# A change to a kernel

A Trainium2 kernel in raw Bass. Each change is traced through the code before it is run; then its result is given, and at the end why.

## The inputs

From the reference program:

~~~python
D_MODEL = 2048
BATCH = 1
SEQ = 1024
DEPTH = 1
GRID_W = 64
NA_HEADS = 8
NA_HEAD_DIM = 128
NA_WIDTH = NA_HEADS * NA_HEAD_DIM
NA_KR_MAX = 8
NA_KC = 16
ML_HEADS = 4
ML_QK_DIM = 128
ML_V_DIM = 256
ML_QK_WIDTH = ML_HEADS * ML_QK_DIM
ML_V_WIDTH = ML_HEADS * ML_V_DIM
ML_CHUNK = 64
CONV_W = 5
N_GATES = 4 * ML_HEADS
D_MIX = NA_WIDTH + ML_V_WIDTH
N_IN = 3 * NA_WIDTH + 2 * ML_QK_WIDTH + 2 * ML_V_WIDTH + N_GATES
IN_SPLITS = (NA_WIDTH, 2 * NA_WIDTH, 3 * NA_WIDTH,
             3 * NA_WIDTH + ML_QK_WIDTH,
             3 * NA_WIDTH + 2 * ML_QK_WIDTH,
             3 * NA_WIDTH + 2 * ML_QK_WIDTH + ML_V_WIDTH,
             3 * NA_WIDTH + 2 * ML_QK_WIDTH + 2 * ML_V_WIDTH)
N_EXPERTS = 16
CAPACITY_FACTOR = 2
D_EXPERT = 1024
EPS = 1e-6
kernel_name = 'hybrid_na_mlstm_ec_encoder'
_drawn_inputs = setup_inputs
def setup_inputs(seed: int = 0) -> dict:
    key = jax.random.key(seed)
    ks = jax.random.split(key, 16)
    f32 = jnp.float32
    def nrm(k, shape, scale):
        return jax.random.normal(k, shape, f32) * scale
    fb = jnp.linspace(3.0, 6.0, ML_HEADS, dtype=f32)
    zb = jnp.zeros((ML_HEADS,), f32)
    gate_base = jnp.concatenate([zb, fb, zb, fb])
    return {
        'x': nrm(ks[0], (BATCH, SEQ, D_MODEL), 1.0),
        'norm_mix_g': 1.0 + nrm(ks[1], (DEPTH, D_MODEL), 0.02),
        'w_in': nrm(ks[2], (DEPTH, D_MODEL, N_IN), D_MODEL ** -0.5),
        'b_gates': gate_base[None, :] + nrm(ks[3], (DEPTH, N_GATES), 0.1),
        'conv_w': nrm(ks[4], (DEPTH, CONV_W, 2 * ML_QK_WIDTH), CONV_W ** -0.5),
        'conv_b': nrm(ks[5], (DEPTH, 2 * ML_QK_WIDTH), 0.02),
        'na_rpb': nrm(ks[6], (DEPTH, NA_HEADS, 2 * NA_KR_MAX - 1, 2 * NA_KC - 1), 0.1),
        'na_norm_g': 1.0 + nrm(ks[7], (DEPTH, NA_WIDTH), 0.02),
        'ml_norm_g': 1.0 + nrm(ks[8], (DEPTH, ML_V_WIDTH), 0.02),
        'w_out': nrm(ks[9], (DEPTH, D_MIX, D_MODEL), D_MIX ** -0.5),
        'norm_ffn_g': 1.0 + nrm(ks[10], (DEPTH, D_MODEL), 0.02),
        'w_router': nrm(ks[11], (DEPTH, D_MODEL, N_EXPERTS), D_MODEL ** -0.5),
        'w_gate': nrm(ks[12], (DEPTH, N_EXPERTS, D_MODEL, D_EXPERT), D_MODEL ** -0.5),
        'w_up': nrm(ks[13], (DEPTH, N_EXPERTS, D_MODEL, D_EXPERT), D_MODEL ** -0.5),
        'w_down': nrm(ks[14], (DEPTH, N_EXPERTS, D_EXPERT, D_MODEL), D_EXPERT ** -0.5),
        'final_norm_g': 1.0 + nrm(ks[15], (D_MODEL,), 0.02),
    }
def setup_inputs(seed=0):
    import zlib
    import numpy as np
    out = dict(_drawn_inputs(seed))
    spreads = {}
    factors = {'conv_b': 6.63,
     'na_norm_g': 3.956,
     'ml_norm_g': 7.227,
     'norm_ffn_g': 4.26,
     'final_norm_g': 2.749}
    for name, (base, spread) in spreads.items():
        noise = np.random.default_rng([zlib.crc32(name.encode()), seed]).standard_normal(out[name].shape)
        drawn = base * np.exp(spread * noise) if base else spread * noise
        out[name] = __import__('jax').numpy.asarray(drawn.astype(out[name].dtype))
    for name, factor in factors.items():
        out[name] = (out[name] * factor).astype(out[name].dtype)
    return out
~~~

## The kernel

This version passes the check below. Parts that the changes do not touch are left out, as marked.

~~~python
import math
from contextlib import ExitStack
import numpy as np
import concourse.bass as bass
from concourse import mybir
from concourse.alu_op_type import AluOpType as ALU
F32 = mybir.dt.float32
F32R = mybir.dt.float32r
U32 = mybir.dt.uint32
ACT = mybir.ActivationFunctionType
AX = mybir.AxisListType
P = 128
SEQ, D = 1024, 2048
TT = SEQ // P
KD = D // P
NAH, HD = 8, 128
GW = 64
ROWS = SEQ // GW
KR, KC = 8, 16
MLH, DK, DV = 4, 128, 256
CONVW = 5
NE, CAP, DE = 16, 128, 1024
KE = DE // P
EPS = 1e-6
NEG = -1e30
BW = 512
BLK = 12
ROWBLK = 6
OBLK = 4
CPB = KD // 2
RING = 4
GWC = KD * 16 + 32
NBH = 6 * SEQ + 2 * (14 * GW + 9 * GW + 9 * GW + 5 * P) + 64
# ... lines 34 to 44 stand in the diff
        self.past = past or eng.wait_ge
    def enter(self, turn, per):
# ... lines 47 to 50 left out
    def settle(self):
        if self.turn is None:
            self.done += 1
            self.eng.wait_ge(self.sem, self.done)
        else:
            self.inside += 1
            self.past(self.sem, self.turn * self.per + (self.done + self.inside))
def trunk(nc, t):
    ctx = ExitStack()
    with ctx:
        def sb(name, shape, dt=F32, stack=None):
            return (stack or ctx).enter_context(nc.sbuf_tensor(name, shape, dt))
        def sem(name):
            return ctx.enter_context(nc.semaphore(name))
        ident = sb("ident", [P, P])
# ... lines 66 to 152 left out
        osq = sb("osq", [P, BW], F32, outp)
# ... lines 154 to 156 left out
        lgs.enter_context(nc.sbuf_tensor("under_gain_na", [P, 3 * ORING * BW + D], F32))
        lgT = sb("lgT", [NE, SEQ], F32, lgs)
        lgs.close()
        gq = ExitStack()
        gq.enter_context(nc.sbuf_tensor("under_t0", [P, 3 * RING * 1024 + 4 * BW], F32))
        qrows = sb("qrows", [P, 2, SEQ], F32, gq)
        gq.close()
        mlo = ExitStack()
        mlo.enter_context(nc.sbuf_tensor("under_stage", [P, 3 * RING * 1024 + 4 * BW], F32))
# ... lines 166 to 192 stand in the diff
        besti = sb("besti", [NE, CAP], U32, picks)
        bestf = sb("bestf", [NE, CAP], F32, picks)
# ... lines 195 to 206 stand in the diff
        S = {}
        for n in ("const_in ident_done raw0 raw1 raw2 raw3 xt0 xt1 xnat0 xnat1 xn_sq hT_hi hT_lo w_hi w_lo w_used "
# ... lines 209 to 212 left out
                  "bias_ready qk_done scored na_max exp_done transposed pt_evicted pv_done na_step na_out_done "
                  "na_saved ml0 ml1 hcols_ready kn_ready den_done fwd_out kn_out st_ready st_out wexp_done masked kw_done qkw_done "
# ... lines 215 to 221 stand in the diff
        rawsem = [S[f"raw{i}"] for i in range(4)]
        stsem = [S[f"st{i}"] for i in range(4)]
# ... lines 224 to 227 left out
        xasem = [S["xa0"], S["xa1"]]
        rxsem = xtsem + xasem
# ... lines 230 to 238 stand in the diff
        def flat2(a):
            return a.rearrange("p a b -> p (a b)")
        def by_chunk(bank):
            return bank.rearrange("p (k c) -> p k c", c=P)
        SC = [flat2(ps[:, 0:2, :]), flat2(ps[:, 2:4, :])]
        PTP = flat2(ps[:, 4:6, :])
# ... lines 245 to 256 stand in the diff
            if m >= 4:
                eng.wait_ge(S["w_used"], 7 * b + (m - 3))
            elif m < 3:
                eng.wait_ge(S["w_used"], 7 * b + (m - 2))
            else:
                eng.wait_ge(S["bank_ready"], 8 * b)
        def o_tiles(i):
            lo, hi = OGROUPS[i // OBLK]
            return range(lo, hi)
        def o_consumed(eng, q):
            i, k = q // KD, q % KD
            if k == KD - 1:
                eng.wait_ge(S["bank_ready"], 8 * BLK + 4 * i + 4)
            else:
                eng.wait_ge(S["w_used"], 7 * BLK + (KD - 1) * i + k + 1)
        block = ctx.enter_context(nc.Block())
        @block.sync
        def _(sp):
            def fetch(b, m):
                if not (isinstance(b, int) and b == 0 and m < 4):
                    sp.wait_ge(S["w_lo"], CPB * b + (m - 3))
                src = t["w_stream"][bass.ds(CPB * b + m, 1), :, :].rearrange("a p c -> (a p) c")
                sp.dma_start(raw[:, m % RING, :], src).then_inc(rawsem[m % RING], 16)
# ... lines 280 to 292 left out
            def fetch_out(q):
# ... lines 294 to 296 left out
                src = t["w_stream"][CPB * (BLK + i % OBLK) + k // 2, :, (k % 2) * BW:(k % 2 + 1) * BW]
                sp.dma_start(oraw[:, q % ORING, :], src).then_inc(rawsem[q % ORING], 16)
            def fetch_x(i):
# ... lines 300 to 303 left out
                lo, b = OGROUPS[i // OBLK][0], i % OBLK
                src = t["x"].rearrange("(n p) c -> p n c", p=P)[:, lo:lo + 4, b * BW:(b + 1) * BW]
                sp.dma_start(ox[:, i % 2, :, :], src).then_inc(oxinsem[i % 2], 16)
            def fetch_bias(i, hb):
                h = 2 * i + hb
                for r in range(2):
                    at = bass.AP(t["rpb_rep"].tensor, h * (15 * GW * 127) + ((1 - r) * GW * 127 + GW - 1),
# ... lines 311 to 355 left out
            def fetch_mix(i, p, wait=True, parts="OAB"):
                rows = bass.ds((2 * i + p) * P, P)
# ... lines 358 to 360 left out
                    sp.dma_start(mixO[p], t["rows"][rows, 2048:3072]).then_inc(xasem[p], 16)
                if "A" in parts:
                    if wait:
                        sp.wait_ge(S["asm_tr"], 8 * i + (4 * p - 6))
                    sp.dma_start(mixA[p], t["na"][rows, :]).then_inc(xasem[p], 16)
                if "B" in parts:
                    if wait:
                        sp.wait_ge(S["asm_tr"], 8 * i + (4 * p - 4))
                    sp.dma_start(mixB[p], t["ml"][rows, :]).then_inc(xasem[p], 16)
            for h in range(MLH):
                if h == MLH - 1:
                    sp.wait_ge(S["na_saved"], 16)
                    for p in range(2):
                        fetch_mix(0, p, wait=False, parts="OA")
# ... lines 375 to 378 left out
                sp.sem_inc(S["mh_free"], 1)
                if h + 2 < MLH:
                    fetch_ml(h + 2)
            for p in range(2):
                fetch_mix(0, p, wait=False, parts="B")
# ... lines 384 to 387 left out
            for i in range(OHB):
# ... lines 389 to 393 left out
            def fetch_x1(T):
                sp.dma_start(rx[:, T % 4, :], t["x1"][T * P:(T + 1) * P, :]).then_inc(rxsem[T % 4], 16)
            def store_normed(T):
                sp.wait_ge(S["r_norm"], T + 1)
                sp.dma_start(t["out"][T * P:(T + 1) * P, :], rh[:, T % 2, :]).then_inc(houtsem[T % 2], 16)
# ... lines 399 to 423 stand in the diff
            for T in range(TT):
                store_normed(T)
# ... lines 426 to 431 left out
        def _(pool):
            def past(s, v):
                pool.wait_ge(s, v)
                pool.sem_inc(S["pool_past"], 1)
            step = Steps(pool, S["pool_step"], past)
            pool.memset(ident[:, :], 0.0).then_inc(S["pool_step"], 1)
# ... lines 438 to 514 left out
            def prepare(i, hb, first):
# ... lines 516 to 524 left out
                for r in range(2):
                    rows = slice(r * GW, (r + 1) * GW)
# ... lines 527 to 552 left out
            pool.sem_inc(S["kw_done"], 1)
# ... lines 554 to 569 left out
            with pool.Fori(0, TT // 2) as i:
                for p in range(2):
                    past(xasem[p], 48 * i + 48)
                    pool.tensor_tensor(mixO[p], mixO[p], gain_ml[:, :], ALU.mult).then_inc(S["asm_gate"], 1)
                    pool.wait_ge(S["asm_mean"], 2 * i + (p + 1))
                    pool.tensor_tensor(rs[:, p, :], msq[:, p, :], half[:, 0:5], ALU.pow).then_inc(S["rs_done"], 1)
            for i in range(OHB):
                b = i % OBLK
                for j, n in enumerate(o_tiles(i)):
                    at = (slice(n * P, (n + 1) * P), slice(b * BW, (b + 1) * BW))
                    pool.wait_ge(S["o_x1"], 4 * i + j + 1)
                    pool.dma_start(t["x1"][at], ox[:, i % 2, j, :]).then_inc(ox1stsem[i % 2], 16)
                    pool.wait_ge(S["o_og"], 4 * i + j + 1)
                    pool.dma_start(t["h2"][at], og[:, j, :]).then_inc(stsem[j], 16)
            pool.wait_ge(S["rtok_mean"], 1)
            pool.tensor_tensor(rtok[:, :], rmean[:, :], half[:, :], ALU.pow).then_inc(S["rtok_done"], 1)
# ... lines 586 to 592 stand in the diff
                pool.wait_ge(m, 64 * OHB // 2)
# ... lines 594 to 627 stand in the diff
                    pool.tensor_tensor(rstd[:, p:p + 1], rsmall[:, 4 + p:5 + p], half[:, 0:1], ALU.pow).then_inc(S["r_rstd"], 1)
        @block.scalar
        def _(act):
            step = Steps(act, S["act_step"])
            def high(b, m):
                act.wait_ge(rawsem[m % RING], 32 * b + 16 * (m // RING + 1))
                if not (isinstance(b, int) and b == 0 and m < 4):
                    chunk_free(act, b, m)
                act.activation(whi[:, m % RING, :], raw[:, m % RING, :], ACT.Copy).then_inc(S["w_hi"], 1)
            def evict_rows(b, func=ACT.Copy):
                for n in range(8):
                    act.wait_ge(S["bank_ready"], 8 * b + (n + 1))
                    if not (isinstance(b, int) and b == 0 and n < 4):
# ... lines 641 to 645 left out
            act.activation(wg_hi[:, :], wg_raw[:, :], ACT.Copy).then_inc(S["wg_hi"], 1)
            for k in range(KD):
# ... lines 648 to 650 left out
                act.activation(a_hi[:, k, :], (t0, t1)[k % 2][:, :], ACT.Copy, scale=gmix[:, k:k + 1]).then_inc(S["hT_hi"], 1)
# ... lines 652 to 723 left out
            act.sem_inc(S["t_done"], 2)
            with act.Fori(0, MLH // 2) as i:
                for hb in range(2):
# ... lines 727 to 739 left out
                    for u in range(16):
# ... lines 741 to 745 left out
                        act.activation(inter[:, u % 2, :], ps[:, 6 + u % 2, 0:DV + 1], ACT.Copy,
                                       scale=hcols[:, hb, n, 2, d:d + 1]).then_inc(S["t_done"], 1)
# ... lines 748 to 792 left out
            def out_turned(i, j):
# ... lines 794 to 796 left out
                act.activation(ogT[:, :, j * P:(j + 1) * P], by_chunk(ps[:, 4 * (i % 2) + j, :]), ACT.Copy).then_inc(S["o_trout"], 1)
            for q in range(ORING, OHB * KD):
                out_high(q)
                i, k = q // KD - 1, q % KD - ORING + 1
                if i >= 0:
                    if 0 <= k < 4:
                        out_square(i, k)
                    elif 4 <= k < 8:
                        out_turned(i, k - 4)
            for j in range(4):
                out_square(OHB - 1, j)
            for j in range(4):
                out_turned(OHB - 1, j)
            act.wait_ge(S["smax"], 2)
            act.activation(affs[:, :, :], affs[:, :, :], ACT.Exp).then_inc(S["r_exp"], 1)
# ... lines 812 to 869 stand in the diff
                act.activation(squares[:, :], rx[:, p, :], ACT.Square, accum_out=rsmall[:, p:p + 1]).then_inc(S["r_sq"], 1)
            with act.Fori(0, TT // 4) as i:
# ... lines 872 to 874 left out
        def _(dve):
            step = Steps(dve, S["dve_step"])
            def low(b, m):
                dve.wait_ge(S["w_hi"], CPB * b + (m + 1))
                dve.tensor_tensor(wlo[:, m % RING, :], raw[:, m % RING, :], whi[:, m % RING, :].bitcast(F32), ALU.subtract)\
# ... lines 880 to 882 left out
            dve.tensor_tensor(wg_lo[:, :], wg_raw[:, :], wg_hi[:, :].bitcast(F32), ALU.subtract).then_inc(S["wg_done"], 1)
            for k in range(KD):
# ... lines 885 to 887 left out
                dve.scalar_tensor_tensor(out=a_lo[:, k, :], in0=(t0, t1)[k % 2][:, :], scalar=gmix[:, k:k + 1],
                                         in1=a_hi[:, k, :].bitcast(F32), op0=ALU.mult, op1=ALU.subtract).then_inc(S["hT_lo"], 1)
# ... lines 890 to 895 left out
            dve.tensor_scalar(meansq[:, :], meansq[:, :], 1.0 / D, EPS, ALU.mult, ALU.add).then_inc(S["meansq_done"], 1)
# ... lines 897 to 942 left out
            for r, way in ways:
# ... lines 944 to 946 left out
                at = 0 if way > 0 else 2
# ... lines 948 to 983 left out
            def feats_low(b, turn, turns, last):
                step.enter(turn, 2 * (CONVW - 1))
                for m in range(3, CPB):
                    low(b, m)
                    if m in (4, 6):
# ... lines 989 to 994 left out
                        for j in range(1, CONVW):
                            last_one = dve.scalar_tensor_tensor(out=t0[:, :], in0=t2[:, j:j + 1024], scalar=cw[:, q, j:j + 1],
# ... lines 997 to 1041 left out
            for q in range(4):
                src = ps[:, 4 + 2 * (q // 2):6 + 2 * (q // 2), :].rearrange("p a (n r) -> p (a n) r", r=P)
                src = src[:, :, 64 * (q % 2):64 * (q % 2) + 64].rearrange("p n (d h) -> p n d h", d=2)[:, :, :, 0:MLH]
# ... lines 1045 to 1116 left out
            def scale_mix(i, p):
# ... lines 1118 to 1125 left out
                for h in range(MLH):
                    at = slice(h * DV, (h + 1) * DV)
# ... lines 1128 to 1165 left out
            def out_logits(i):
                g, b = i // OBLK, i % OBLK
                dve.wait_ge(S["o_logit"], i + 1)
                at = lgT[:, g * BW:(g + 1) * BW]
# ... lines 1170 to 1184 left out
            dve.wait_ge(S["o_sq"], 4 * OHB)
            dve.tensor_reduce(out=rmean[:, :], in_=oss[:, :, :], axis=AX.X, op=ALU.add).then_inc(S["dve_step"], 1)
            step.settle()
            dve.tensor_scalar(rmean[:, :], rmean[:, :], 1.0 / D, EPS, ALU.mult, ALU.add).then_inc(S["rtok_mean"], 1)
# ... lines 1189 to 1192 left out
            dve.tensor_tensor(affs[:, :, :], lg, bc(rtok[:, :], NE), ALU.mult).then_inc(S["dve_step"], 1)
            step.settle()
            dve.tensor_reduce(out=smx[:, :], in_=affs[:, :, :], axis=AX.X, op=ALU.max).then_inc(S["smax"], 1)
            dve.wait_ge(S["smax"], 1)
            dve.tensor_tensor(affs[:, :, :], affs[:, :, :], bc(smx[:, :], NE), ALU.subtract).then_inc(S["smax"], 1)
            dve.wait_ge(S["r_exp"], 1)
            dve.tensor_reduce(out=smx[:, :], in_=affs[:, :, :], axis=AX.X, op=ALU.add).then_inc(S["dve_step"], 1)
# ... lines 1200 to 1202 left out
            dve.tensor_tensor(affs[:, :, :], affs[:, :, :], bc(smx[:, :], NE), ALU.mult).then_inc(S["affn"], 1)
            dve.wait_ge(S["aff_out"], 2)
            for r in range(TOPR):
                at = slice(8 * r, 8 * r + 8)
                dve.max(best[:, at], affT[:, :]).then_inc(S["dve_step"], 1)
                step.settle()
                dve.max_index(besti[:, at], best[:, at], affT[:, :]).then_inc(S["dve_step"], 1)
                step.settle()
                if r < TOPR - 1:
                    dve.match_replace(out=affT[:, :], in_to_replace=best[:, at], in_values=affT[:, :], imm_value=-1.0)\
                        .then_inc(S["dve_step"], 1)
                    step.settle()
            dve.tensor_copy(bestf[:, :], besti[:, :]).then_inc(S["affn"], 1)
# ... lines 1216 to 1267 stand in the diff
                dve.tensor_scalar(rsmall[:, 4 + p:5 + p], rsmall[:, p:p + 1], 1.0 / D, EPS, ALU.mult, ALU.add).then_inc(S["r_mean"], 1)
            def r_normal(i, p):
                dve.wait_ge(S["r_rstd"], 4 * i + (p + 1))
                dve.wait_ge(S["rh_free"], 4 * i + (p + 1))
                dve.scalar_tensor_tensor(out=rh[:, p % 2, :], in0=rx[:, p, :], scalar=rstd[:, p:p + 1], in1=gbc[:, :],
                                         op0=ALU.mult, op1=ALU.mult).then_inc(S["r_norm"], 1)
            with dve.Fori(0, TT // 4) as i:
# ... lines 1275 to 1278 left out
        def _(pe):
            def rows_block(b, src_hi, src_lo, first=False, bank_wait=True):
                for k in range(KD):
# ... lines 1282 to 1286 left out
                    hi = whi[:, m % RING, (k % 2) * BW:(k % 2 + 1) * BW]
                    lo = wlo[:, m % RING, (k % 2) * BW:(k % 2 + 1) * BW]
# ... lines 1289 to 1299 left out
            def feats_block(b, bank_wait=True):
                for k in range(KD):
# ... lines 1302 to 1304 left out
                    for g in range(4):
                        at = (k % 2) * BW + g * P
                        hi, lo = whi[:, m % RING, at:at + P], wlo[:, m % RING, at:at + P]
# ... lines 1308 to 1324 left out
            for k in range(KD):
                for w, a in ((wg_hi, a_hi), (wg_lo, a_hi), (wg_hi, a_lo)):
                    at = P * (k // 8) + 4 * (k % 8)
# ... lines 1328 to 1421 left out
            with pe.Fori(0, TT // 2) as i:
                for p in range(2):
                    T = 2 * i + p
                    pe.wait_ge(S["asm_scaled"], T + 1)
                    for g in range(4):
                        pe.wait_ge(S["mixT_lo"], 4 * T + (g + 1))
                        src = mixA[p] if g < 2 else mixB[p]
                        for j in range(4):
                            at = (4 * (g % 2) + j) * P
# ... lines 1431 to 1443 left out
            for i in range(OHB):
                for k in range(KD):
                    pe.wait_ge(S["w_lo"], CPB * BLK + KD * i + k + 1)
                    hi, lo = ohi[:, k % ORING, :], olo[:, k % ORING, :]
# ... lines 1448 to 1465 left out
            logits(OHB - 1)
            pe.wait_ge(S["o_lgout"], OHB)
            for n in range(TT):
                last = pe.transpose(ps[:, 6, n * NE:(n + 1) * NE], lgT[:, n * P:(n + 1) * P], ident[0:NE, 0:NE])
            last.then_inc(S["aff_tr"], 1)
            pe.wait_ge(S["affn"], 1)
            for n in range(TT):
                last = pe.transpose(ps[0:NE, n // 4, (n % 4) * P:(n % 4 + 1) * P], affs[:, n, :], ident[:, :])
                if n % 4 == 3:
                    last.then_inc(S["aff_tr"], 1)
            pe.wait_ge(S["aff_out"], 2)
            pe.wait_ge(S["affn"], 2)
# ... lines 1478 to 1546 stand in the diff
    "rpb_rep": (NAH, 15, GW, 127), "h2": (SEQ, D),
}
def kernel(x, norm_mix_g, w_in, b_gates, conv_w, conv_b, na_rpb, na_norm_g, ml_norm_g,
           w_out, norm_ffn_g, w_router, w_gate, w_up, w_down, final_norm_g):
# ... lines 1551 to 1554 left out
    w_mix = np.concatenate(cols_, axis=1).reshape(CPB, 2, P, BLK, BW).transpose(3, 0, 2, 1, 4)
    w_o = w_out[0].reshape(CPB, 2, P, OBLK, BW).transpose(3, 0, 2, 1, 4)
# ... lines 1557 to 1577 left out
~~~

## The check

Each version is built for the chip and then run in the instruction-level simulator with its race detector on. The run must end, and the outputs must be finite and agree with the reference within bounds. A version can fail by a data race, a semaphore race, a deadlock, NaN or inf, wrong values, a read of memory that it has not written, or a refusal by the build. The simulator fills memory that was never written with NaN and refuses most reads of bytes that still belong to an earlier tile. The race detector takes semaphore waits and drains, with what follows from them, as order. Queue order serves between TensorE's matmuls and transposes, except in the row-tile case below; on another engine it does not order a compute instruction's write after an earlier compute instruction's read, whatever the distance. It also counts as data races, when nothing orders them, two engines on one PSUM bank and 32-partition quadrant, reads included; two matmuls from different row tiles of one tiling mode into one bank and quadrant; and two Pool instructions in which different Q7 cores both read or both write the same 16 partitions, the cores being counted from each operand's start partition. A wait on an engine's compute instruction covers its earlier compute instructions. Most reads of SBUF or PSUM bytes last written under another tensor's name are refused, padding included.

## Change 1, to the kernel above

~~~diff
--- before.py
+++ after.py
@@ -34,11 +34,18 @@
 LNS = -0.5 * math.log(DK)
 GATEROW = (0, 64, 32, 96)
 TOPR = CAP // 8
-ERAW, ESPL = 24, 6
+ERING, EDEEP = 4, 10
 OGROUPS = ((0, 4), (4, 8))
 OHB = OBLK * len(OGROUPS)
 ORING = 4
-EPC = 2 * KD + 2 * KE
+PAIRS = [("gu", 0, k) for k in range(KD)]
+for _e in range(1, NE):
+    PAIRS += [("gu", _e, k) for k in range(KD)] + [("d", _e - 1, k) for k in range(KE)]
+PAIRS += [("d", NE - 1, k) for k in range(KE)]
+NP = len(PAIRS)
+ENDS = [(a == "gu" and k == KD - 1) or (a == "d" and k == KE - 1) for a, _, k in PAIRS]
+USED = [sum(not x for x in ENDS[:p + 1]) for p in range(NP)]
+LANDED = [sum(32 if PAIRS[q][0] == "gu" else 16 for q in range(p % EDEEP, p + 1, EDEEP)) for p in range(NP)]
 class Steps:
     def __init__(self, eng, sem, past=None):
         self.eng, self.sem, self.done, self.inside, self.turn, self.per = eng, sem, 0, 0, None, 0
@@ -166,27 +173,23 @@
         mh = sb("mh", [P, 2, TT, DV], F32, mlo)
         mlo.close()
         exps = ExitStack()
-        gbc = sb("gbc", [P, D], F32, exps)
         rsmall = sb("rsmall", [P, 8], F32, exps)
         gateT = sb("gateT", [P, NE], F32, exps)
         tokT = sb("tokT", [P, NE], U32, exps)
-        tokg = sb("tokg", [P, 1], U32, exps)
-        toks = sb("toks", [P, 1], U32, exps)
-        gcol = sb("gcol", [P, 1], F32, exps)
-        rcol = sb("rcol", [P, 1], F32, exps)
+        rcols = sb("rcols", [P, NE], F32, exps)
         smx = sb("smx", [P, TT], F32, exps)
         rmean = sb("rmean", [P, TT], F32, exps)
         rtok = sb("rtok", [P, TT], F32, exps)
         affs = sb("affs", [P, TT, NE], F32, exps)
-        sb("even_ehi", [P, 288], F32, exps)
-        ehi = sb("ehi", [P, ESPL, 1024], F32R, exps)
-        elo = sb("elo", [P, ESPL, 1024], F32R, exps)
+        sb("even_ehi", [P, 176], F32, exps)
+        ehi = sb("ehi", [P, ERING, D], F32R, exps)
+        elo = sb("elo", [P, ERING, D], F32R, exps)
         xg = sb("xg", [P, D], F32, exps)
         xh = sb("xh", [P, KD, P], F32R, exps)
         xl = sb("xl", [P, KD, P], F32R, exps)
         hact = sb("hact", [P, DE], F32, exps)
-        hh = sb("hh", [P, KE, P], F32R, exps)
-        hl = sb("hl", [P, KE, P], F32R, exps)
+        hh = sb("hh", [P, 2 * KE, P], F32R, exps)
+        hl = sb("hl", [P, 2 * KE, P], F32R, exps)
         picks = ExitStack()
         affT = sb("affT", [NE, SEQ], F32, picks)
         best = sb("best", [NE, CAP], F32, picks)
@@ -195,12 +198,13 @@
         picks.close()
         ey = sb("ey", [P, D], F32, exps)
         last = ExitStack()
-        eraw = sb("eraw", [P, ERAW, 1024], F32, last)
+        eraw = sb("eraw", [P, 2 * EDEEP, 1024], F32, last)
         last.close()
         last = ExitStack()
         rx = sb("rx", [P, 4, D], F32, last)
         squares = sb("squares", [P, D], F32, last)
         rh = sb("rh", [P, 2, D], F32, last)
+        gbc = sb("gbc", [P, D], F32, last)
         last.close()
         exps.close()
         ps = ctx.enter_context(nc.psum_tensor("ps", [P, 8, BW], F32))
@@ -215,7 +219,7 @@
                   "kv_done num_done xa0 xa1 rs_done asm_stats gain_in asm_gate asm_mean asm_scaled asm_tr mixT_hi mixT_lo "
                   "rc_in r_sq r_mean r_rstd r_norm rh_free smax r_exp affn aff_tr o_xin0 o_xin1 o_x1 o_og o_sq o_tr o_trout o_logit o_lgout o_x1st0 o_x1st1 rtok_mean rtok_done rtok_saved rcol_in "
                   "aff_out best_out e_hi e_lo e_used gu_ready silu2 hmul xtr x_hi x_lo htr h_hi "
-                  "h_lo y_ready y_out tokg_done toks_done gcol_done gathered scattered ey_free intr_done t_done "
+                  "h_lo y_ready y_out gathered scattered intr_done t_done "
                   "c_zeroed c_updated hs_done ml_head_done ml_saved mh_free ones_done gate_act gate_arg gate_out "
                   "gates_in h_out0 h_out1").split():
             S[n] = sem(n)
@@ -230,9 +234,9 @@
         oxinsem = [S["o_xin0"], S["o_xin1"]]
         ox1stsem = [S["o_x1st0"], S["o_x1st1"]]
         nqsem, nkvsem, nbsem, mlsem = ([S[n + "0"], S[n + "1"]] for n in ("nq", "nkv", "nb", "ml"))
-        ersem = rawsem + nqsem + nkvsem + nbsem + mlsem
+        ersem = rawsem + nqsem + nkvsem + nbsem
         RX0 = [16 * KD // 2] * 2 + [48 * (TT // 2)] * 2
-        ER0 = [32 * BLK + 16 * OHB * KD // RING] * RING + [16 * (NAH // 2)] * 2 + [32 * (NAH // 2)] * 4 + [80 * (MLH // 2)] * 2
+        ER0 = [32 * BLK + 16 * OHB * KD // RING] * RING + [16 * (NAH // 2)] * 2 + [32 * (NAH // 2)] * 4
         KEY0 = [0, 0, 0, 1, 2, 3, 4, 4]
         BROW = [7, 5, 3, 3, 3, 3, 3, 1]
         WIDE = [8 * GW, 8 * GW] + [9 * GW] * 4 + [8 * GW, 8 * GW]
@@ -245,12 +249,26 @@
         mixA = [t0[:, :], flat2(stage[:, 0:2, :])]
         mixB = [t2[:, 0:1024], rstd_bc[:, :]]
         mixO = [t1[:, :], flat2(stage[:, 2:4, :])]
-        def used(e, j):
-            if j in (30, 31):
-                return S["gu_ready"], e + 1
-            if j in (46, 47):
-                return S["y_ready"], 4 * e + 4
-            return S["e_used"], 44 * e + (j + 1 if j < 30 else j - 1)
+        def pair_used(eng, p):
+            e = PAIRS[p][1]
+            if not ENDS[p]:
+                eng.wait_ge(S["e_used"], USED[p])
+            elif PAIRS[p][0] == "gu":
+                eng.wait_ge(S["gu_ready"], e + 1)
+            else:
+                eng.wait_ge(S["y_ready"], 4 * e + 4)
+        def x_split(e):
+            return (hh, hl) if e == 0 else (xh, xl)
+        def x_bank(e, g):
+            return ps[:, g if e < 2 else (2, 3, 0, 1)[g], :]
+        def h_bank(e, g):
+            return ps[:, (4 if e == 0 else 0) + g, :]
+        def h_cols(e, g):
+            return slice(KE * (e % 2) + 4 * g, KE * (e % 2) + 4 * g + 4)
+        def gu_bank(e, c):
+            return ps[:, (4 if e == 0 else 0) + c, :]
+        def y_bank(e, c):
+            return ps[:, (0 if e == NE - 1 else 4) + c, :]
         def ml_unit(u):
             return (u // 2, 0) if u % 2 == 0 else (TT - 1 - u // 2, 1)
         def chunk_free(eng, b, m):
@@ -399,25 +417,21 @@
             def normed_free(T):
                 sp.wait_ge(houtsem[T % 2], 16 * (T // 2 + 1))
                 sp.sem_inc(S["rh_free"], 1)
-            def fetch_piece(e, j):
-                if not (isinstance(e, int) and e == 0 and j < ERAW):
-                    sp.wait_ge(S["e_lo"], EPC * e + (j - ERAW + 1))
-                k = j // 2 if j < 2 * KD else (j - 2 * KD) // 2
-                if j < 2 * KD:
-                    src = t[("w_gate", "w_up")[j % 2]][bass.ds(e, 1), k * P:(k + 1) * P, :]
+            def fetch_pair(p):
+                if p >= EDEEP:
+                    sp.wait_ge(S["e_lo"], p - EDEEP + 1)
+                kind, e, k = PAIRS[p]
+                q, rows = p % EDEEP, slice(k * P, (k + 1) * P)
+                if kind == "gu":
+                    sp.dma_start(eraw[:, 2 * q, :], t["w_gate"][e, rows, :]).then_inc(ersem[q], 16)
+                    sp.dma_start(eraw[:, 2 * q + 1, :], t["w_up"][e, rows, :]).then_inc(ersem[q], 16)
                 else:
-                    src = t["w_down"][bass.ds(e, 1), k * P:(k + 1) * P, (j % 2) * 1024:(j % 2 + 1) * 1024]
-                sp.dma_start(eraw[:, j % ERAW, :], src.rearrange("a p c -> (a p) c")).then_inc(ersem[(j // 2) % (ERAW // 2)], 16)
+                    sp.dma_start(flat2(eraw[:, 2 * q:2 * q + 2, :]), t["w_down"][e, rows, :]).then_inc(ersem[q], 16)
             sp.wait_ge(S["bank_ready"], 8 * BLK + 4 * OHB)
-            for j in range(ERAW):
-                fetch_piece(0, j)
+            for p in range(NP):
+                fetch_pair(p)
+            sp.wait_ge(S["scattered"], 16 * NE)
             sp.dma_start(gbc[:, :], t["g_final"].partition_broadcast(P)).then_inc(S["rc_in"], 16)
-            for j in range(ERAW, EPC):
-                fetch_piece(0, j)
-            with sp.Fori(1, NE) as e:
-                for j in range(EPC):
-                    fetch_piece(e, j)
-            sp.wait_ge(S["ey_free"], NE + 1)
             sp.sem_inc(S["rh_free"], 2)
             for T in range(4):
                 fetch_x1(T)
@@ -586,7 +600,6 @@
             pool.wait_ge(S["rtok_done"], 1)
             pool.dma_start(t["rtok_d"].rearrange("(t p) c -> p (t c)", p=P), rtok[:, :],
                            allow_slow_non_contiguous=True).then_inc(S["rtok_saved"], 16)
-            pool.sem_inc(S["ey_free"], 1)
             for j in range(4):
                 pool.wait_ge(stsem[j], 32 * BLK + 16 * OHB)
             for m in ox1stsem:
@@ -594,34 +607,22 @@
             pool.wait_ge(S["rtok_saved"], 16)
             pool.wait_ge(S["best_out"], 2)
             def gather(e):
-                pool.tensor_copy(tokg[:, :], tokT[:, bass.ds(e, 1)]).then_inc(S["tokg_done"], 1)
-                if isinstance(e, int):
-                    pool.wait_ge(S["tokg_done"], e + 1)
-                else:
-                    past(S["tokg_done"], e + 1)
                 pool.indirect_dma_start(out=xg[:, :], out_offset=None, in_=t["h2"],
-                                        in_offset=bass.IndirectOffsetOnAxis(ap=tokg[:, 0:1], axis=0)).then_inc(S["gathered"], 16)
+                                        in_offset=bass.IndirectOffsetOnAxis(ap=tokT[:, e:e + 1], axis=0)).then_inc(S["gathered"], 16)
+                pool.indirect_dma_start(out=rcols[:, e:e + 1], out_offset=None, in_=t["rtok_d"],
+                                        in_offset=bass.IndirectOffsetOnAxis(ap=tokT[:, e:e + 1], axis=0)).then_inc(S["rcol_in"], 16)
             def add_outputs(e):
-                past(S["y_out"], 4 * e + 8)
-                pool.indirect_dma_start(out=t["x1"], out_offset=bass.IndirectOffsetOnAxis(ap=toks[:, 0:1], axis=0),
+                pool.wait_ge(S["y_out"], 4 * e + 4)
+                pool.indirect_dma_start(out=t["x1"], out_offset=bass.IndirectOffsetOnAxis(ap=tokT[:, e:e + 1], axis=0),
                                         in_=ey[:, :], in_offset=None, compute_op=ALU.add).then_inc(S["scattered"], 16)
-                past(S["scattered"], 16 * e + 16)
-                pool.sem_inc(S["ey_free"], 1)
-            def columns(e):
-                pool.tensor_copy(toks[:, :], tokT[:, bass.ds(e, 1)]).then_inc(S["toks_done"], 1)
-                pool.tensor_copy(gcol[:, :], gateT[:, bass.ds(e, 1)]).then_inc(S["gcol_done"], 1)
-                past(S["toks_done"], e + 1)
-                pool.indirect_dma_start(out=rcol[:, :], out_offset=None, in_=t["rtok_d"],
-                                        in_offset=bass.IndirectOffsetOnAxis(ap=toks[:, 0:1], axis=0)).then_inc(S["rcol_in"], 16)
             gather(0)
-            with pool.Fori(0, NE - 1) as e:
-                past(S["xtr"], 4 * e + 4)
-                past(S["gathered"], 16 * e + 16)
-                gather(e + 1)
-                columns(e)
+            for e in range(1, NE):
+                pool.wait_ge(S["xtr"], 4 * e)
+                gather(e)
+                if e >= 3:
+                    add_outputs(e - 3)
+            for e in range(NE - 3, NE):
                 add_outputs(e)
-            columns(NE - 1)
-            add_outputs(NE - 1)
             with pool.Fori(0, TT // 4) as i:
                 for p in range(4):
                     pool.wait_ge(S["r_mean"], 4 * i + (p + 1))
@@ -812,58 +813,61 @@
             for a in range(2):
                 act.wait_ge(S["aff_tr"], a + 2)
                 act.activation(affT[:, a * BW:(a + 1) * BW], ps[0:NE, a, :], ACT.Copy).then_inc(S["aff_out"], 1)
-            def piece_high(e, j):
-                slot = (j // 2) % (ERAW // 2)
-                act.wait_ge(ersem[slot], 32 * (EPC // ERAW) * e + (32 * (j // ERAW + 1) + ER0[slot]))
-                if j >= ESPL:
-                    act.wait_ge(*used(e, j - ESPL))
-                elif not (isinstance(e, int) and e == 0):
-                    act.wait_ge(*used(e - 1, j + EPC - ESPL))
-                act.activation(ehi[:, j % ESPL, :], eraw[:, j % ERAW, :], ACT.Copy).then_inc(S["e_hi"], 1)
+            def pair_high(p):
+                act.wait_ge(ersem[p % EDEEP], ER0[p % EDEEP] + LANDED[p])
+                if p >= ERING:
+                    pair_used(act, p - ERING)
+                act.activation(ehi[:, p % ERING, :], flat2(eraw[:, 2 * (p % EDEEP):2 * (p % EDEEP) + 2, :]), ACT.Copy)\
+                    .then_inc(S["e_hi"], 1)
             def x_high(e, g):
                 act.wait_ge(S["xtr"], 4 * e + (g + 1))
-                act.activation(flat2(xh[:, 4 * g:4 * g + 4, :]), ps[:, 6 + g % 2, :], ACT.Copy).then_inc(S["x_hi"], 1)
+                act.activation(flat2(x_split(e)[0][:, 4 * g:4 * g + 4, :]), x_bank(e, g), ACT.Copy).then_inc(S["x_hi"], 1)
             def h_high(e, g):
                 act.wait_ge(S["htr"], 2 * e + (g + 1))
-                act.activation(flat2(hh[:, 4 * g:4 * g + 4, :]), ps[:, 4 + g, :], ACT.Copy).then_inc(S["h_hi"], 1)
-            def expert(e, last):
-                for j in range(ESPL, 30 + ESPL):
-                    piece_high(e, j)
+                act.activation(flat2(hh[:, h_cols(e, g), :]), h_bank(e, g), ACT.Copy).then_inc(S["h_hi"], 1)
+            def silu(e, c):
                 act.wait_ge(S["rcol_in"], 16 * e + 16)
                 act.wait_ge(S["gu_ready"], e + 1)
-                for c in range(2):
-                    act.activation(hact[:, c * BW:(c + 1) * BW], ps[:, c, :], ACT.Silu, scale=rcol[:, 0:1]).then_inc(S["silu2"], 1)
-                if last:
-                    h_high(e, 0)
-                    h_high(e, 1)
-                else:
-                    x_high(e + 1, 0)
-                    x_high(e + 1, 1)
-                    h_high(e, 0)
-                    h_high(e, 1)
-                    x_high(e + 1, 2)
-                    x_high(e + 1, 3)
-                for j in range(30 + ESPL, EPC):
-                    piece_high(e, j)
-                if not last:
-                    for j in range(ESPL):
-                        piece_high(e + 1, j)
-                act.wait_ge(S["gcol_done"], e + 1)
-                act.wait_ge(S["ey_free"], e + 1)
-                for c in range(2):
-                    act.wait_ge(S["y_ready"], 4 * e + (c + 1))
-                    act.activation(ey[:, c * BW:(c + 1) * BW], ps[:, 4 + c, :], ACT.Copy, scale=gcol[:, 0:1]).then_inc(S["y_out"], 1)
+                act.activation(hact[:, c * BW:(c + 1) * BW], gu_bank(e, c), ACT.Silu, scale=rcols[:, e:e + 1]).then_inc(S["silu2"], 1)
+            def y_evict(e, c):
+                if e:
+                    act.wait_ge(S["scattered"], 16 * e)
+                act.wait_ge(S["y_ready"], 4 * e + (c + 1))
+                act.activation(ey[:, c * BW:(c + 1) * BW], y_bank(e, c), ACT.Copy, scale=gateT[:, e:e + 1]).then_inc(S["y_out"], 1)
             for j in range(4):
                 act.wait_ge(stsem[j], 32 * BLK + 16 * OHB)
             for m in ox1stsem:
                 act.wait_ge(m, 64 * OHB // 2)
-            for j in range(ESPL):
-                piece_high(0, j)
+            for p in range(ERING):
+                pair_high(p)
             for g in range(4):
                 x_high(0, g)
-            with act.Fori(0, NE - 1) as e:
-                expert(e, False)
-            expert(NE - 1, True)
+            for p in range(ERING, NP):
+                kind, e, k = PAIRS[p - ERING]
+                if kind == "gu" and k == KD - 1:
+                    silu(e, 0)
+                    silu(e, 1)
+                pair_high(p)
+                if kind == "gu" and e == 0 and k == 8:
+                    for g in range(4):
+                        x_high(1, g)
+                if kind == "gu" and e == 1 and k == 4:
+                    h_high(0, 0)
+                    h_high(0, 1)
+                if kind == "d" and e + 1 < NE and k == 2:
+                    h_high(e + 1, 0)
+                    h_high(e + 1, 1)
+                if kind == "d" and e + 2 < NE and k == 3:
+                    x_high(e + 2, 0)
+                    x_high(e + 2, 1)
+                if kind == "d" and e + 2 < NE and k == 4:
+                    x_high(e + 2, 2)
+                    x_high(e + 2, 3)
+                if kind == "d" and k == KE - 1:
+                    for c in range(4):
+                        y_evict(e, c)
+            for c in range(4):
+                y_evict(NE - 1, c)
             def r_square(i, p):
                 act.wait_ge(rxsem[p], 16 * i + (RX0[p] + 16))
                 act.wait_ge(S["r_sq"], 4 * i + p)
@@ -1216,52 +1220,49 @@
             dve.wait_ge(S["aff_tr"], 4)
             dve.tensor_copy(gateT[:, :], ps[:, 0, 0:NE]).then_inc(S["best_out"], 1)
             dve.tensor_copy(tokT[:, :], ps[:, 0, NE:2 * NE]).then_inc(S["best_out"], 1)
-            def piece_low(e, j):
-                dve.wait_ge(S["e_hi"], EPC * e + (j + 1))
-                dve.tensor_tensor(elo[:, j % ESPL, :], eraw[:, j % ERAW, :], ehi[:, j % ESPL, :].bitcast(F32), ALU.subtract)\
-                    .then_inc(S["e_lo"], 1)
+            def pair_low(p):
+                dve.wait_ge(S["e_hi"], p + 1)
+                dve.tensor_tensor(elo[:, p % ERING, :], flat2(eraw[:, 2 * (p % EDEEP):2 * (p % EDEEP) + 2, :]),
+                                  ehi[:, p % ERING, :].bitcast(F32), ALU.subtract).then_inc(S["e_lo"], 1)
             def x_low(e, g):
                 dve.wait_ge(S["x_hi"], 4 * e + (g + 1))
-                dve.tensor_tensor(flat2(xl[:, 4 * g:4 * g + 4, :]), ps[:, 6 + g % 2, :],
-                                  flat2(xh[:, 4 * g:4 * g + 4, :]).bitcast(F32), ALU.subtract).then_inc(S["x_lo"], 1)
+                hi, lo = x_split(e)
+                dve.tensor_tensor(flat2(lo[:, 4 * g:4 * g + 4, :]), x_bank(e, g),
+                                  flat2(hi[:, 4 * g:4 * g + 4, :]).bitcast(F32), ALU.subtract).then_inc(S["x_lo"], 1)
             def h_low(e, g):
                 dve.wait_ge(S["h_hi"], 2 * e + (g + 1))
-                dve.tensor_tensor(flat2(hl[:, 4 * g:4 * g + 4, :]), ps[:, 4 + g, :],
-                                  flat2(hh[:, 4 * g:4 * g + 4, :]).bitcast(F32), ALU.subtract).then_inc(S["h_lo"], 1)
-            def expert(e, last):
-                for j in range(ESPL, 30 + ESPL):
-                    piece_low(e, j)
-                for c in range(2):
-                    dve.wait_ge(S["silu2"], 2 * e + (c + 1))
-                    dve.scalar_tensor_tensor(out=hact[:, c * BW:(c + 1) * BW], in0=ps[:, 2 + c, :], scalar=rcol[:, 0:1],
-                                             in1=hact[:, c * BW:(c + 1) * BW], op0=ALU.mult, op1=ALU.mult).then_inc(S["hmul"], 1)
-                if last:
-                    h_low(e, 0)
-                    h_low(e, 1)
-                else:
-                    x_low(e + 1, 0)
-                    x_low(e + 1, 1)
-                    h_low(e, 0)
-                    h_low(e, 1)
-                    x_low(e + 1, 2)
-                    x_low(e + 1, 3)
-                for j in range(30 + ESPL, EPC):
-                    piece_low(e, j)
-                if not last:
-                    for j in range(ESPL):
-                        piece_low(e + 1, j)
-                dve.wait_ge(S["gcol_done"], e + 1)
-                dve.wait_ge(S["ey_free"], e + 1)
-                for c in range(2, 4):
-                    dve.wait_ge(S["y_ready"], 4 * e + (c + 1))
-                    dve.tensor_scalar(ey[:, c * BW:(c + 1) * BW], ps[:, 4 + c, :], gcol[:, 0:1], None, ALU.mult).then_inc(S["y_out"], 1)
-            for j in range(ESPL):
-                piece_low(0, j)
+                at = h_cols(e, g)
+                dve.tensor_tensor(flat2(hl[:, at, :]), h_bank(e, g), flat2(hh[:, at, :]).bitcast(F32), ALU.subtract)\
+                    .then_inc(S["h_lo"], 1)
+            def h_mul(e, c):
+                dve.wait_ge(S["silu2"], 2 * e + (c + 1))
+                dve.scalar_tensor_tensor(out=hact[:, c * BW:(c + 1) * BW], in0=gu_bank(e, 2 + c), scalar=rcols[:, e:e + 1],
+                                         in1=hact[:, c * BW:(c + 1) * BW], op0=ALU.mult, op1=ALU.mult).then_inc(S["hmul"], 1)
+            for p in range(ERING):
+                pair_low(p)
             for g in range(4):
                 x_low(0, g)
-            with dve.Fori(0, NE - 1) as e:
-                expert(e, False)
-            expert(NE - 1, True)
+            for p in range(ERING, NP):
+                kind, e, k = PAIRS[p - ERING]
+                if kind == "gu" and k == KD - 1:
+                    h_mul(e, 0)
+                    h_mul(e, 1)
+                pair_low(p)
+                if kind == "gu" and e == 0 and k == 8:
+                    for g in range(4):
+                        x_low(1, g)
+                if kind == "gu" and e == 1 and k == 4:
+                    h_low(0, 0)
+                    h_low(0, 1)
+                if kind == "d" and e + 1 < NE and k == 2:
+                    h_low(e + 1, 0)
+                    h_low(e + 1, 1)
+                if kind == "d" and e + 2 < NE and k == 3:
+                    x_low(e + 2, 0)
+                    x_low(e + 2, 1)
+                if kind == "d" and e + 2 < NE and k == 4:
+                    x_low(e + 2, 2)
+                    x_low(e + 2, 3)
             dve.wait_ge(S["rc_in"], 48)
             def r_mean(i, p):
                 dve.wait_ge(S["r_sq"], 4 * i + (p + 1))
@@ -1478,69 +1479,70 @@
             pe.transpose(ps[:, 0, 0:NE], best[:, :], ident[0:NE, 0:NE])
             pe.transpose(ps[:, 0, NE:2 * NE], bestf[:, :], ident[0:NE, 0:NE]).then_inc(S["aff_tr"], 1)
             def xt(e, g):
-                if g >= 2:
-                    pe.wait_ge(S["x_lo"], 4 * e + (g - 1))
+                pe.wait_ge(S["gathered"], 16 * e + 16)
                 for j in range(4):
                     k = 4 * g + j
-                    last = pe.transpose(ps[:, 6 + g % 2, j * P:(j + 1) * P], xg[:, k * P:(k + 1) * P], ident[:, :])
+                    last = pe.transpose(x_bank(e, g)[:, j * P:(j + 1) * P], xg[:, k * P:(k + 1) * P], ident[:, :])
                 last.then_inc(S["xtr"], 1)
             def ht(e, g):
-                pe.wait_ge(S["hmul"], 2 * e + (g + 1))
+                pe.wait_ge(S["hmul"], 2 * e + 2)
                 for j in range(4):
                     k = 4 * g + j
-                    last = pe.transpose(ps[:, 4 + g, j * P:(j + 1) * P], hact[:, k * P:(k + 1) * P], ident[:, :])
+                    last = pe.transpose(h_bank(e, g)[:, j * P:(j + 1) * P], hact[:, k * P:(k + 1) * P], ident[:, :])
                 last.then_inc(S["htr"], 1)
-            def expert(e, last_one):
+            def gate_up(e):
                 pe.wait_ge(S["x_lo"], 4 * e + 4)
+                hi, lo = x_split(e)
                 for k in range(KD):
-                    pe.wait_ge(S["e_lo"], EPC * e + (2 * k + 2))
-                    for a, parts in ((xh, (ehi, elo)), (xl, (ehi,))):
-                        for j in range(2):
-                            for c in range(2):
-                                for w in parts:
-                                    last = pe.matmul(ps[:, 2 * j + c, :], a[:, k, :], w[:, (2 * k + j) % ESPL, c * BW:(c + 1) * BW],
-                                                     start=(k == 0 and a is xh and w is ehi), stop=(k == KD - 1 and a is xl))
-                    if k < KD - 1:
-                        last.then_inc(S["e_used"], 2)
-                    else:
-                        last.then_inc(S["gu_ready"], 1)
-                pe.wait_ge(S["y_out"], 4 * e + 4)
-                if not last_one:
-                    pe.wait_ge(S["gathered"], 16 * e + 32)
-                    xt(e + 1, 0)
-                    xt(e + 1, 1)
-                ht(e, 0)
-                ht(e, 1)
-                if not last_one:
-                    xt(e + 1, 2)
-                    xt(e + 1, 3)
+                    p = PAIRS.index(("gu", e, k))
+                    pe.wait_ge(S["e_lo"], p + 1)
+                    for a, parts in ((hi, (ehi, elo)), (lo, (ehi,))):
+                        for c in range(4):
+                            for w in parts:
+                                last = pe.matmul(gu_bank(e, c), a[:, k, :], w[:, p % ERING, c * BW:(c + 1) * BW],
+                                                 start=(k == 0 and a is hi and w is ehi), stop=(k == KD - 1 and a is lo))
+                    last.then_inc(S["gu_ready"] if k == KD - 1 else S["e_used"], 1)
+                    if e == 0 and k == 8:
+                        for g in range(4):
+                            xt(1, g)
+                    if e == 1 and k == 4:
+                        ht(0, 0)
+                        ht(0, 1)
+            def down(e):
+                pe.wait_ge(S["h_lo"], 2 * e + 2)
+                if 0 < e < NE - 1:
+                    pe.wait_ge(S["y_out"], 4 * e)
                 for k in range(KE):
-                    if k % 4 == 0:
-                        pe.wait_ge(S["h_lo"], 2 * e + (k // 4 + 1))
-                    if k == 0:
-                        pe.wait_ge(S["h_lo"], 2 * e + 2)
-                        if not last_one:
-                            pe.wait_ge(S["x_lo"], 4 * e + 8)
-                    j0 = 2 * KD + 2 * k
-                    pe.wait_ge(S["e_lo"], EPC * e + (j0 + 2))
+                    p = PAIRS.index(("d", e, k))
+                    pe.wait_ge(S["e_lo"], p + 1)
+                    h = KE * (e % 2) + k
                     for c in range(4):
-                        sl = (j0 + c // 2) % ESPL
-                        at = slice((c % 2) * BW, (c % 2 + 1) * BW)
-                        pe.matmul(ps[:, 4 + c, :], hh[:, k, :], ehi[:, sl, at], start=(k == 0), stop=False)
-                        pe.matmul(ps[:, 4 + c, :], hh[:, k, :], elo[:, sl, at], start=False, stop=False)
-                        last = pe.matmul(ps[:, 4 + c, :], hl[:, k, :], ehi[:, sl, at], start=False, stop=(k == KE - 1))
+                        at = slice(c * BW, (c + 1) * BW)
+                        pe.matmul(y_bank(e, c), hh[:, h, :], ehi[:, p % ERING, at], start=(k == 0), stop=False)
+                        pe.matmul(y_bank(e, c), hh[:, h, :], elo[:, p % ERING, at], start=False, stop=False)
+                        last = pe.matmul(y_bank(e, c), hl[:, h, :], ehi[:, p % ERING, at], start=False, stop=(k == KE - 1))
                         if k == KE - 1:
                             last.then_inc(S["y_ready"], 1)
                     if k < KE - 1:
-                        last.then_inc(S["e_used"], 2)
+                        last.then_inc(S["e_used"], 1)
+                    if e + 1 < NE and k == 2:
+                        ht(e + 1, 0)
+                        ht(e + 1, 1)
+                    if e + 2 < NE and k == 3:
+                        xt(e + 2, 0)
+                        xt(e + 2, 1)
+                    if e + 2 < NE and k == 4:
+                        pe.wait_ge(S["h_lo"], 2 * e + 4)
+                        xt(e + 2, 2)
+                        xt(e + 2, 3)
             pe.wait_ge(S["best_out"], 2)
-            pe.sem_inc(S["y_out"], 4)
-            pe.wait_ge(S["gathered"], 16)
             for g in range(4):
                 xt(0, g)
-            with pe.Fori(0, NE - 1) as e:
-                expert(e, False)
-            expert(NE - 1, True)
+            gate_up(0)
+            for e in range(1, NE):
+                gate_up(e)
+                down(e - 1)
+            down(NE - 1)
 SCRATCH = {
     "rstd_d": (SEQ,), "rtok_d": (SEQ, 1), "x1": (SEQ, D), "rows": (SEQ, 3 * 1024), "feats": (24, P, SEQ), "conv": (8, P, SEQ),
     "m_rows": (8, SEQ), "decays": (8, TT), "q_rows": (2, P, SEQ), "na": (SEQ, 1024), "ml": (SEQ, 1024),
~~~

### Trace

1. The hunks in order.
- Constants: ERAW, ESPL and EPC go. ERING 4, EDEEP 10, PAIRS, ENDS, USED and LANDED come.
- SBUF: gbc moves to the last overlay. tokg, toks, gcol and rcol go, and rcols [P,16] comes. ehi and elo become [P,4,2048], hh and hl become [P,16,128], eraw becomes 20 x 1024.
- Semaphores: tokg_done, toks_done, gcol_done and ey_free go. ersem shrinks to ten.
- Helpers pair_used, x_split, x_bank, h_bank, h_cols, gu_bank and y_bank.
- Sync: fetch_pair, unrolled, with the gbc load after `scattered`.
- Pool: gather issues two DMAs (gathered, rcol_in). add_outputs lags by three experts.
- Scalar and Vector: pair_high/pair_low, x, h, silu and h_mul unrolled. Scalar evicts all of y.
- TensorE: gate_up(e), then down(e-1), with transposes inside.

2. Space. Small tensors: 32 + 64 + 64 + 64 + 96 + 512 + 704 = 1536 bytes. Then ehi and elo 65536, xg 8192, xh and xl 16384, hact 4096, hh and hl 16384, ey 8192, eraw 81920. The sum is 202240. The old sum, with its four one-column tensors padded to 32 bytes, is 202752. The new eraw spans offsets 120320 to 202240, inside the old 104448 to 202752. The last overlay needs 64 KiB, below 80. The space closes.

3. Pair order. gu0 takes p = 0..15, gu1 16..31, d0 32..39, gu2 40..55, and d15 ends at 383, so NP = 384. TensorE runs gate_up(0), gate_up(1), down(0), ..., down(15), the same order. USED[8] = 9 matches nine e_used increments. USED[14] = 15, and p = 15 is an end signalled by gu_ready 1. d0 k=7 (p = 39) is signalled by y_ready 4. `pair_used(act, p - ERING)` guards the ehi slot. elo follows through e_hi.

4. Raw ring. fetch_pair(p) waits `S["e_lo"], p - EDEEP + 1`. For p = 10 that is 1, so pair 0 is split before its slot is rewritten. ersem has 4 + 2 + 2 + 2 = 10 entries, and ER0 lists ten. For p = 0, LANDED = 32. Slot 2 holds p = 2, 12, 22, 32, so LANDED[32] = 32*3 + 16 = 112, with d0's single DMA counted once. A later pair's DMAs on a slot are issued only after the earlier pair's were consumed, so partial counts of two pairs cannot mix.

5. PSUM, first experts. xt(0) fills banks 0..3 after best_out 2. gate_up(0) waits x_lo 4 and writes 4..7. After k = 8, xt(1) writes 0..3, already read. gate_up(1) waits x_lo 8 and writes 0..3. After its k = 4, ht(0) writes 4 and 5 behind `S["hmul"], 2 * e + 2`. h_mul follows silu2, so banks 4..7 have all been read. down(0) writes 4..7 after h_lo 2. No collision.

6. PSUM, a middle trip, e = 5. down(5) waits y_out 20, so y(4) has left 4..7. After k = 2, ht(6) writes 0 and 1 behind hmul 14, which frees banks 0..3 of gate_up(6). After k = 3, xt(7, 0..1) goes to banks 2 and 3. After k = 4, the wait h_lo 14 frees 0 and 1 for xt(7, 2..3). gate_up(7) waits x_lo 32. Last trip: down(15) uses banks 0..3 after h_lo 32, with h_mul(15) done.

7. Split operands. x_split(0) is all sixteen columns of hh/hl. h_high(0) overwrites columns 0..7 after htr, whose transposes follow gate_up(0) on TensorE. h(1) takes 8..15. x_high(e+2) overwrites xh after xtr transposes that follow gate_up(e+1). hact is rewritten by silu(e+1) only after gu_ready e+2, which follows ht(e). These close.

8. Could the queues lock? Scalar reaches silu(0) before pair_high(19). TensorE needs only pairs up to 15 for gu_ready 1. h_high(e+1) comes after pair_high of d_e k=6, while TensorE waits for h_lo after k=4, whose pair is already split. y_evict(1) needs scattered 16, issued by Pool at e = 3 after xtr 12, which xt(2) in down(0) supplies. For e = 15, y_evict runs after the loop, which stops at d15 k=3. No cycle.

9. gathered. gather(e) waits `S["xtr"], 4 * e`. xt(e-1) waited for gathered 16e, so each earlier xg gather is complete before the next is issued. scattered: y_evict(e) waits scattered 16e before y_out reaches 4e+4, so those are serial too.

10. rcol_in. Is its partial count equally protected? Each gather ends with
`in_offset=bass.IndirectOffsetOnAxis(ap=tokT[:, e:e + 1], axis=0)).then_inc(S["rcol_in"], 16)`
and Scalar waits `S["rcol_in"], 16 * e + 16`. Pool issues xg(0), rcols(0), then waits xtr 4. That wait rests on gathered 16 only, the DMA issued before rcols(0), so it says nothing about rcols(0). Pool then issues xg(1) and rcols(1) with the same semaphore. After xtr 8, met at k = 8 of gate_up(0), it issues rcols(2) as well.

11. Meanwhile silu(0) waits rcol_in 16, and it is reached only about gu_ready 1. Three DMAs on rcol_in can then have been issued, with nothing making DMA 1's sixteen land before DMA 2's. The first Pool wait that carries rcol_in is `S["y_out"], 4 * e + 4` in add_outputs(0), at loop trip e = 3, after rcols(3) was issued. The Trainium skill's DMA page says that the sixteen engines finish independently, that completion is not FIFO per issuing engine, and that two DMAs in flight on one semaphore can fill each other's counts. Same-queue issue alone does not put the counts of two DMAs in flight in order.

12. The removed code had the missing link: columns(e) issued the rcol DMA, and add_outputs(e) then waited for y_out, which Scalar reaches only after its rcol_in wait. The new gather loop dropped it. For e = 5, rcols(6) and rcols(7) may be in flight when 96 is awaited.

13. The rest. The gbc load waits scattered 256, after all eraw reads. ey's first write follows y_ready, hence the last read of the pick tensors. tokT and gateT are complete at best_out 2. rtok_d is read after rtok_saved.

14. Weighing. Buffers, banks and queue order hold up. The one fault is the wait on rcol_in at silu(0). It is structural, so a detector of such waits should meet it on any schedule. Values would probably be right in simulation, since rcols(0) is issued long before. The forecast is a semaphore race on rcol_in. The same gap could also be reported as a data race on rcols.

Verdict before the run: it fails with a semaphore race (chance of passing: 13 in 100).

### Result

The version failed with a semaphore race.

~~~text
SemaphoreRace: Activation (I-4859) waits for semaphore $218 rcol_in >= 32, which can be met by Pool (I-2831) (incremented it to 32) and also by Pool (I-2838) (incremented it to 48): on hardware the wait may pass after either.
~~~

## Trying a fix

Step 11 found this fault; the message shows it at e = 1. Scalar's `rcol_in >= 32` can be met with increments of rcols(1), I-2831, or rcols(2), I-2838. Pool must wait for `rcol_in` 16e before gather(e); one semaphore then suffices. `gathered` and `scattered` are already serial.

~~~diff
--- before.py
+++ after.py
@@ -619,4 +619,5 @@
             for e in range(1, NE):
                 pool.wait_ge(S["xtr"], 4 * e)
+                pool.wait_ge(S["rcol_in"], 16 * e)
                 gather(e)
                 if e >= 3:
~~~

Before rcols(e) is issued, Pool has seen all 16e increments of the earlier ones, so they come after everything that Scalar's wait for 16e counts. The new wait needs only DMAs already issued, so it adds no cycle, and no count or byte of space changes. The remaining risk is a fault in the new PSUM order, slot reuse or final stage that the first report hid. The trace found none there, so a pass is likely. Chance of passing: 84 in 100.

The patched version passed the check.

The run confirms that one Pool wait removes the reported race and that no other fault shows; it does not show behaviour on a chip, where the patched version was not run. The patch cures the fault. Placed before `gather(e)`, the wait also holds back the `xg` gather, which the fault does not require. Between the two DMAs inside `gather`, for e above 0, it would hold only the `rcols` one.

## Why change 1 failed

The deciding rule is in the message and in the Trainium skill's DMA page, which says that two DMAs in flight on one semaphore can fill each other's counts, and reports stale reads on trn2 from this. Before the change, `past(S["y_out"], 4 * e + 8)` put each later `rcol_in` DMA after Scalar's wait on the one before it.

A chip could be harmed: `silu(1)` or the multiply behind it could read a column of `rcols` that has not landed. This is not run on a chip.

The trace in hindsight. The forecast before the first run was right. Step 10 and the first two sentences of step 12 decided it: `xtr` carries `gathered` for the neighbouring DMA, and the link through `y_out` was dropped.

Step 11 is false in "The first Pool wait that carries rcol_in" being `y_out`. `xtr` 12 comes from `xt(2, 3)` in `down(0)`, after `ht(1, 0)` waited for `hmul` 4, hence `silu(1)` and `rcol_in` 32. That precedes `rcols(3)`.

Step 12 is false in "rcols(6) and rcols(7) may be in flight": `rcols(7)` waits for `xtr` 28, which follows `ht(5)` and so `rcol_in` 96. Of the two, `rcols(6)` alone can be in flight.

Step 14 is false in "The one fault is the wait on rcol_in at silu(0)": the message names the wait for 32, in `silu(1)`. Why the wait for 16 was not named stays open. The patched version passed with a wait that covers both.

To carry over. When a loop is reordered so that DMAs on one semaphore are issued earlier, check for each wait on it that every increment the wait does not count is ordered after the wait, or after all the increments that it counts, and trace that order through the other engines. DMAs that one wait counts together may be in flight together, as the `w_gate` and `w_up` loads of a pair are.
